# A change to a kernel

A Trainium2 kernel in raw Bass. Each change is traced through the code before it is run; then its result is given, and at the end why.

## The inputs

From the reference program:

~~~python
D_MODEL = 1024
BATCH = 1
SEQ = 512
DEPTH = 1
CHUNK = 64
Q_BLOCK = 128
FOX_HEADS = D_MODEL // 128
FOX_HD = 64
FOX_W = FOX_HEADS * FOX_HD
ML_HEADS = 4
ML_HD = D_MODEL // 8
ML_W = ML_HEADS * ML_HD
CONV_K = 4
N_MEM = 256
X_HEADS = 4
X_HD = D_MODEL // X_HEADS
D_FF = 4 * D_MODEL
N_BRANCH = 2
EPS = 1e-6
SPLIT_SIZES = (FOX_W, FOX_W, FOX_W, FOX_HEADS,
               2 * ML_W, ML_W, ML_W, ML_HEADS, ML_HEADS,
               N_BRANCH * D_MODEL)
IN_WIDTH = sum(SPLIT_SIZES)
SPLIT_POINTS = tuple(int(s) for s in np.cumsum(SPLIT_SIZES)[:-1])
kernel_name = "hybrid_fox_mlstm_gated_trunk"
_drawn_inputs = setup_inputs
def setup_inputs(seed: int = 0) -> dict:
    key = jax.random.key(seed)
    ks = jax.random.split(key, 32)
    f32 = jnp.float32
    def nrm(k, shape, fan_in):
        return jax.random.normal(k, shape, f32) * (fan_in ** -0.5)
    def gain(k, shape):
        return 1.0 + 0.02 * jax.random.normal(k, shape, f32)
    return {
        "x": jax.random.normal(ks[0], (BATCH, SEQ, D_MODEL), f32),
        "mem": jax.random.normal(ks[1], (BATCH, N_MEM, D_MODEL), f32),
        "norm_mix": gain(ks[2], (DEPTH, D_MODEL)),
        "norm_xattn": gain(ks[3], (DEPTH, D_MODEL)),
        "norm_mem": gain(ks[4], (DEPTH, D_MODEL)),
        "norm_mlp": gain(ks[5], (DEPTH, D_MODEL)),
        "w_in": nrm(ks[6], (DEPTH, D_MODEL, IN_WIDTH), D_MODEL),
        "b_fox_f": jax.random.uniform(ks[7], (DEPTH, FOX_HEADS), f32, 2.0, 5.0),
        "b_mlstm_i": 0.1 * jax.random.normal(ks[8], (DEPTH, ML_HEADS), f32),
        "b_mlstm_f": jax.random.uniform(ks[9], (DEPTH, ML_HEADS), f32, 3.0, 6.0),
        "b_gate": 0.01 * jax.random.normal(ks[10], (DEPTH, N_BRANCH * D_MODEL), f32),
        "conv_w": nrm(ks[11], (DEPTH, CONV_K, 2 * ML_W), CONV_K),
        "conv_b": 0.01 * jax.random.normal(ks[12], (DEPTH, 2 * ML_W), f32),
        "mlstm_norm": gain(ks[13], (DEPTH, ML_W)),
        "w_up_fox": nrm(ks[14], (DEPTH, FOX_W, D_MODEL), FOX_W),
        "w_up_mlstm": nrm(ks[15], (DEPTH, ML_W, D_MODEL), ML_W),
        "w_mix_out": nrm(ks[16], (DEPTH, D_MODEL, D_MODEL), D_MODEL),
        "w_xq": nrm(ks[17], (DEPTH, D_MODEL, D_MODEL), D_MODEL),
        "w_xkv": nrm(ks[18], (DEPTH, D_MODEL, 2 * D_MODEL), D_MODEL),
        "w_xo": nrm(ks[19], (DEPTH, D_MODEL, D_MODEL), D_MODEL),
        "w_mlp_in": nrm(ks[20], (DEPTH, D_MODEL, D_FF), D_MODEL),
        "w_mlp_out": nrm(ks[21], (DEPTH, D_FF, D_MODEL), D_FF),
        "norm_final": gain(ks[22], (D_MODEL,)),
    }
def setup_inputs(seed=0):
    import zlib
    import numpy as np
    out = dict(_drawn_inputs(seed))
    spreads = {}
    factors = {'norm_mix': 4.647,
     'norm_xattn': 8.0,
     'norm_mem': 8.0,
     'norm_mlp': 9.179,
     'b_mlstm_i': 64.0,
     'b_gate': 8.0,
     'conv_b': 24.327,
     'mlstm_norm': 8.0,
     'norm_final': 22.46}
    for name, (base, spread) in spreads.items():
        noise = np.random.default_rng([zlib.crc32(name.encode()), seed]).standard_normal(out[name].shape)
        drawn = base * np.exp(spread * noise) if base else spread * noise
        out[name] = __import__('jax').numpy.asarray(drawn.astype(out[name].dtype))
    for name, factor in factors.items():
        out[name] = (out[name] * factor).astype(out[name].dtype)
    return out
~~~

## The kernel

This version passes the check below. Parts that the changes do not touch are left out, as marked.

~~~python
from contextlib import ExitStack
import concourse.bass as bass
from concourse import mybir
F32 = mybir.dt.float32
F32R = mybir.dt.float32r
BF16 = mybir.dt.bfloat16
I32 = mybir.dt.int32
ALU = mybir.AluOpType
ACT = mybir.ActivationFunctionType
AX_X = mybir.AxisListType.X
P = 128
TOK = 512
NT = TOK // P
DM = 1024
KT = DM // P
FF = 4 * DM
MEM = 256
FOX_HEADS, FOX_HD = 8, 64
ML_HEADS, ML_HD = 4, 128
X_HEADS, X_HD = 4, 256
HALF_W = 512
CONV_K = 4
# ... lines 23 to 26 left out
C_MQ, C_MK, C_MV, C_MO, C_MI, C_GF, C_GM = 1544, 2056, 2568, 3080, 3592, 3600, 4624
# ... lines 28 to 34 stand in the diff
SUMMED = {1: (1, 0), 4: (2, 1), 2: (2, 0), 6: (3, 0)}
# ... lines 36 to 40 left out
KB = 1024
# ... lines 42 to 47 stand in the diff
        ("conv_q", "w_in", 0, KT, C_MQ, 4),
# ... lines 49 to 57 left out
        ("up_fox1", "w_up_fox", 0, 4, HALF_W, 4),
# ... lines 59 to 65 stand in the diff
        ("mem_v0", "w_xkv", 0, KT, DM, MEM // P),
# ... lines 67 to 81 left out
    return u
# ... lines 83 to 89 stand in the diff
        cs, groups = range(u[3] // 4), range(u[5])
# ... lines 91 to 93 left out
        if u[0] == "x_out0":
            halves += [(n, j, c, 0, TOK) for c in cs for j in (0, 1)]
            groups = groups[2:]
        if u[0] == "mlp_in0":
# ... lines 98 to 103 stand in the diff
HALVES = make_halves()
HALF_AT = {h[:3]: i for i, h in enumerate(HALVES)}
FIRST_HALF = {h[0]: i for i, h in reversed(list(enumerate(HALVES)))}
def group_end(n, j):
    return HALF_AT[(n, j, UNITS[n][3] // 4 - 1)] + 1
def kind(n):
    return UNITS[n][0].rstrip("0123456789")
def order(n):
    return int(UNITS[n][0][len(kind(n)):] or 0)
def by_tokens(n):
    return kind(n) in ("fox_v", "ml_v", "mix", "mem_v", "x_out", "mlp_last")
def in_products(n):
    return UNITS[n][3] > KT
# ... lines 117 to 120 left out
    buf, sums = 1, 0
    for n, (name, w, row0, nk, col0, _) in enumerate(UNITS):
        n_buf = STAGES if name.startswith("mlp") else 2
        pair = SLAB0[n] // 2
# ... lines 125 to 149 left out
LOTS, LOT_OF, FREED, SUM_NO = make_lots()
# ... lines 151 to 157 left out
def make_steps():
    steps = []
    at = {}
    def before(h, *what):
        at.setdefault(h, ([], []))[0].extend(what)
    def after(h, *what):
# ... lines 164 to 174 stand in the diff
    before(first("fox_k") - 2, ("gate_turn", 0))
# ... lines 176 to 212 left out
    for m in range(4):
# ... lines 214 to 224 stand in the diff
            after(group_end(n - 1, i) - 1, ("norm_first", n0 + i))
            after(g, ("norm", n0 + i))
            after(g + (2 if i < NT - 1 else last), ("norm_turn", n0 + i), ("norm_split", n0 + i))
    for t in range(8):
# ... lines 229 to 236 stand in the diff
    hx = first("x_q1")
# ... lines 238 to 246 left out
    pairs = {}
    for pair in range(RING // 2, SLAB0[-1] // 2):
        f = free_after(pair)
        n = max(i for i in range(len(UNITS)) if SLAB0[i] <= 2 * pair)
# ... lines 251 to 257 stand in the diff
    for i, (n, j, c, *_) in enumerate(HALVES):
# ... lines 259 to 268 left out
        now = [p for p in pairs.get(i, []) if second(p)]
# ... lines 270 to 276 stand in the diff
            at_norm = [x[0] for x in rest].index("norm")
# ... lines 278 to 295 left out
    for step, n in steps:
# ... lines 297 to 300 left out
def trunk(nc, x, mem, norm_mix, norm_xattn, norm_mem, norm_mlp, w_in, b_fox_f, b_mlstm_i, b_mlstm_f,
# ... lines 302 to 305 left out
    steps = make_steps()
    with ExitStack() as ctx:
        def sem(name):
            return ctx.enter_context(nc.semaphore(name))
        def sb(name, shape, dt=F32):
            return ctx.enter_context(nc.sbuf_tensor(name, shape, dt))
        ident = sb("ident", [P, P])
        ident_b = sb("ident_b", [P, P], BF16)
        hide_b = sb("hide_b", [P, P], BF16)
        rows = FOX_HEADS + ML_HEADS
# ... lines 316 to 326 stand in the diff
        w16_both = sb("w16_both", [P, KT, 48], F32R)
# ... lines 328 to 344 left out
        def at(name, kb, shape, dt=F32):
            return nc.alloc_sbuf_tensor_at(name, shape, dt, offset=a0 + int(kb * KB))
        stage = [at(f"stage{i}", -73 + 8 * i, [P, LOT, HALF_W]) for i in range(STAGES)]
        prob_b = at("prob_b", -57, [P, 2, TOK])
        decay = at("decay", -53, [P, P * NT * (NT + 1) // 2], F32R)
        w_hi, w_lo = at("w_hi", -48, [P, RING, HALF_W], F32R), at("w_lo", -24, [P, RING, HALF_W], F32R)
        A1 = 96
        act1_hi, act1_lo = at("act1_hi", A1, [P, KT, TOK], F32R), at("act1_lo", A1 + 16, [P, KT, TOK], F32R)
        fq_hi, fk_hi = at("fq_hi", 0, [P, PAIRS, TOK], F32R), at("fk_hi", 8, [P, PAIRS, TOK], F32R)
        fq_lo, fk_lo = at("fq_lo", 70.5, [P, PAIRS, TOK], F32R), at("fk_lo", 78.5, [P, PAIRS, TOK], F32R)
        fox_v = at("fox_v", 16, [P, NT, HALF_W])
# ... lines 356 to 361 left out
        conv_u = at("conv_u", 58, [P, 2, TOK + 16])
# ... lines 363 to 372 left out
# ... lines 373 to 379 stand in the diff
        act2_hi, act2_lo = at("act2_hi", 0, [P, KT, TOK], F32R), at("act2_lo", 16, [P, KT, TOK], F32R)
        mem_k = at("mem_k", 32, [P, KT, MEM])
# ... lines 382 to 388 stand in the diff
# ... lines 389 to 391 left out
        p1, p5, p6, p7 = (at(f"p{i}", kb, [P, 2, HALF_W]) for i, kb in ((1, 72), (5, 76), (6, 80), (7, 88)))
# ... lines 393 to 404 stand in the diff
        s_lot = [sem(f"s_lot{i}") for i in range(STAGES)]
        s_first = [sem("s_first0"), sem("s_first1")]
        s_high = sem("s_high")
        s_low = sem("s_low")
        s_wsum = sem("s_wsum")
        s_fold, s_combined = sem("s_fold"), sem("s_combined")
        s_half = sem("s_half")
        s_taken = [sem("s_taken0"), sem("s_taken1")]
        s_squares, s_scaled, s_nturn = sem("s_squares"), sem("s_scaled"), sem("s_nturn")
        s_nhigh, s_nlow = sem("s_nhigh"), sem("s_nlow")
# ... lines 415 to 427 left out
        s_mturn, s_mgate, s_ymh, s_yml = sem("s_mturn"), sem("s_mgate"), sem("s_ymh"), sem("s_yml")
        s_conv_u = sem("s_conv_u")
        s_acc, s_tanh, s_silu = sem("s_acc"), sem("s_tanh"), sem("s_silu")
        s_merged, s_merh, s_merl = sem("s_merged"), sem("s_merh"), sem("s_merl")
# ... lines 432 to 434 left out
        s_first_sum, s_root = sem("s_first_sum"), sem("s_root")
# ... lines 436 to 440 left out
        def taken(eng, g):
            eng.wait_ge(s_taken[g % 2], g // 2 + 1)
        def group_done(eng, g):
            n = max(i for i in range(len(UNITS)) if GROUP0[i] <= g)
            eng.wait_ge(s_half, group_end(n, g - GROUP0[n]))
# ... lines 446 to 451 left out
        def stage_pair(pair):
            lot, e, _ = LOT_OF[pair]
            return stage[LOTS[lot][3]][:, 2 * e:2 * e + 2, :]
# ... lines 455 to 458 left out
        def x_bank(h, d):
# ... lines 460 to 492 stand in the diff
                if half is None:
                    src = weights[w][row0 + LOT * P * c:row0 + LOT * P * (c + 1), col0:col0 + HALF_W]\
# ... lines 495 to 498 left out
                if buf in held:
# ... lines 500 to 513 stand in the diff
                    for v in (conv_w.rearrange("j (c p) -> (j c) p", p=P), conv_b.rearrange("(c p) -> c p", p=P),
                              b_gate.rearrange("(c p) -> c p", p=P), mlstm_norm.rearrange("(c p) -> c p", p=P)):
                        sp.dma_start(param_rows[row:row + v.shape[0], :], v).then_inc(s_param, 16)
# ... lines 517 to 524 left out
        def _(pool):
            n = 0
            def fill(ins):
                nonlocal n
                ins.then_inc(s_const, 1)
# ... lines 530 to 535 stand in the diff
            fill(pool.memset(beyond[:], -1.0))
# ... lines 537 to 549 stand in the diff
                                    pattern=[[1, P]], channel_multiplier=-1))
# ... lines 551 to 568 left out
            small(bias16[:, 0:8], b_fox_f.partition_broadcast(P))
# ... lines 570 to 588 stand in the diff
            def copy(dst, src, **k):
                return act.activation(dst, src, ACT.Copy, **k)
# ... lines 591 to 598 stand in the diff
                if f >= 0:
                    act.wait_ge(s_half, f + 1)
                r = (2 * pair) % RING
                copy(w_hi[:, r:r + 2, :], stage_pair(pair)).then_inc(s_high, 1)
            def take(g):
# ... lines 604 to 610 stand in the diff
                    act.activation(fq_hi[:, j, :], b[:], ACT.Copy, scale=FOX_HD ** -0.5).then_inc(s_qhigh, 1)
                elif k == "fox_k":
                    copy(fk_hi[:, j, :], b[:]).then_inc(s_qhigh, 1)
                elif k == "fox_v":
                    copy(fox_v[:, j, :], b[:]).then_inc(free, 1)
                elif k == "ml_v":
                    copy(ml_v[:, j, :], b[:]).then_inc(free, 1)
# ... lines 618 to 624 stand in the diff
# ... lines 625 to 631 left out
                elif k in ("gate_fox", "gate_ml"):
# ... lines 633 to 638 left out
# ... lines 639 to 650 stand in the diff
                    act.activation(ff[:, t, :], b[:], ACT.Relu).then_inc(free, 1)
# ... lines 652 to 655 left out
                    copy(act2_hi[:, t, toks], ff[:, t, toks]).then_inc(s_ah, 1)
# ... lines 657 to 668 stand in the diff
                    act.wait_ge(s_scaled, 2 * (n - 1 if n < n_norm else n_norm))
                if 2 <= n < n_norm:
                    act.wait_ge(s_nturn, 2 * (n - 1))
# ... lines 672 to 682 stand in the diff
                if stage_no == 1:
                    act.wait_ge(s_score, X0 + N_X)
# ... lines 685 to 691 stand in the diff
            def result_half(n):
                act.wait_ge(s_root, n - n_norm + 1)
                act.activation(result[:, n % 2, 0:HALF_W], norm_source(n)[:, 0:HALF_W], ACT.Copy,
                               scale=stat[:, n % 2, 2:3]).then_inc(s_result[0], 1)
            for step, n in steps:
# ... lines 697 to 702 left out
                elif step == "norm_scale" and n >= n_norm:
# ... lines 704 to 709 stand in the diff
                        copy(norm_target(n, b)[0],
# ... lines 711 to 719 left out
                elif step == "conv_tanh":
                    act.wait_ge(s_acc, n + 1)
# ... lines 722 to 727 stand in the diff
                    act.activation(soft16[:, 1], soft16[:, 0], ACT.Exp, scale=-1.0).then_inc(s_gexp, 1)
# ... lines 729 to 798 left out
        def _(dve):
# ... lines 800 to 804 left out
            def inverse_root(dst, half, tmp, known=None):
                link(dve.tensor_scalar(dst.bitcast(I32), half.bitcast(I32), -0.5, SEED, ALU.mult, ALU.add))
                for trip in range(3):
                    if dst.shape[1] == 1:
                        link(dve.scalar_tensor_tensor(tmp, dst, half, dst, ALU.mult, ALU.mult))
                    else:
                        link(dve.tensor_tensor(tmp, dst, dst, ALU.mult))
                        link(dve.tensor_tensor(tmp, tmp, half, ALU.mult))
                    ins = dve.scalar_tensor_tensor(dst, tmp, 1.5, dst, ALU.add, ALU.mult)
                    if trip == 2 and known:
                        ins.then_inc(s_root, 1)
                        dve.wait_ge(s_root, known)
                    else:
                        link(ins)
# ... lines 819 to 826 stand in the diff
                lot, e, q = LOT_OF[pair]
# ... lines 828 to 882 left out
            def take(g):
                n = max(i for i in range(len(UNITS)) if GROUP0[i] <= g)
                j, k, b = g - GROUP0[n], kind(n), bank[g % 2]
                free = s_taken[g % 2]
                if k == "fox_q":
                    dve.wait_ge(s_qhigh, j + 1)
                    dve.scalar_tensor_tensor(fq_lo[:, j, :], b[:], FOX_HD ** -0.5, fq_hi[:, j, :].bitcast(F32),
                                             ALU.mult, ALU.subtract).then_inc(free, 1)
                elif k == "fox_k":
# ... lines 892 to 910 left out
                elif k == "up_ml":
# ... lines 912 to 914 left out
                    dve.scalar_tensor_tensor(gate_m[:, j, :], gate_m[:, j, :], 1.0, b[:], ALU.add, ALU.mult)\
                       .then_inc(free, 1)
                    taken(dve, g)
# ... lines 918 to 923 stand in the diff
# ... lines 924 to 943 left out
# ... lines 944 to 959 stand in the diff
# ... lines 960 to 971 left out
            for step, n in steps:
# ... lines 973 to 986 left out
                elif step == "norm_root":
# ... lines 988 to 993 stand in the diff
# ... lines 994 to 1112 left out
        def _(pe):
# ... lines 1114 to 1119 left out
            def source_ready(n, k, end):
# ... lines 1121 to 1128 left out
                    pe.wait_ge(s_ol, k + 1)
# ... lines 1130 to 1136 stand in the diff
            def half(i):
                n, j, c, col, end = HALVES[i]
                nk, g, name = UNITS[n][3], GROUP0[n] + j, kind(n)
                hi, lo = sources.get(name, (act1_hi, act1_lo))
                if c == 0 and g >= 2:
                    taken(pe, g - 2)
                dst = bank[g % 2][:, col:end]
                for k in range(4 * c, 4 * c + 4):
                    slab = SLAB0[n] + k
                    r = slab % RING
                    if name == "fox_v":
                        pe.wait_ge(s_nlow, 2 * j + 1 + k // 4)
                    if j == 0:
                        if k % 2 == 0:
                            pe.wait_ge(s_low, slab // 2 + 1)
                        if name != "fox_v":
                            source_ready(n, k, end)
                    if by_tokens(n):
                        still = [(a[:, k, P * j:P * j + P]) for a in (hi, hi, lo)]
                        moving = [(w[:, r, :]) for w in (w_hi, w_lo, w_hi)]
                    else:
                        still = [(w[:, r, P * j:P * j + P]) for w in (w_hi, w_hi, w_lo)]
                        moving = [(a[:, k, col:end]) for a in (hi, lo, hi)]
                    for q in range(3):
# ... lines 1161 to 1166 stand in the diff
                dst = two[1 + (PRODUCTS * r + q) % 3][:, m, :]
# ... lines 1168 to 1170 left out
                for u in range(4):
# ... lines 1172 to 1187 left out
                    for g, (s, w) in enumerate(((hi, w_hi), (hi, w_lo), (lo, w_hi))):
                        ins = pe.matmul(dst, s, w[:, slab % RING, :], start=(u == 0 and g == 0),
# ... lines 1190 to 1199 stand in the diff
                        k = 4 * b + q
                        ins = pe.transpose(bank[2 + 2 * (n % 2) + b][:, P * q:P * q + P],
                                           scaled[:, n % 2, P * k:P * k + P], ident[:])
                    ins.then_inc(s_nturn, 1)
# ... lines 1204 to 1209 stand in the diff
                        pe.matmul(bank[6][0:16, :], w16_both[:, k, 0:16], act1_lo[:, k, :], start=False, stop=False)
# ... lines 1211 to 1292 left out
            def x_scores(t):
                h, i = (t - X0) // NT, t % NT
                if i == 0:
# ... lines 1296 to 1302 stand in the diff
                                    mem_k[:, 2 * h + d, :], start=(d == 0), stop=(d == 1))
                ins.then_inc(s_score, 1)
# ... lines 1305 to 1349 left out
            pe.wait_ge(s_const, 1)
            for _ in range(WARM_UP):
# ... lines 1352 to 1362 stand in the diff
                    gates()
# ... lines 1364 to 1385 left out
# ... lines 1386 to 1392 stand in the diff
def kernel(**inputs):
# ... lines 1394 to 1398 left out
    for name in _INS:
# ... lines 1400 to 1403 left out
        args.append(nc.dram_tensor(f"in_{name}", a.shape, F32, kind="ExternalInput").ap())
    args.append(nc.dram_tensor("out_0", (TOK, DM), F32, kind="ExternalOutput").ap())
# ... lines 1406 to 1408 left out
~~~

## The check

Each version is built for the chip and then run in the instruction-level simulator with its race detector on. The run must end, and the outputs must be finite and agree with the reference within bounds. A version can fail by a data race, a semaphore race, a deadlock, NaN or inf, wrong values, a read of memory that it has not written, or a refusal by the build. The simulator fills memory that was never written with NaN and refuses most reads of bytes that still belong to an earlier tile.

## Change 1, to the kernel above

~~~diff
--- before.py
+++ after.py
@@ -28,7 +28,7 @@
 RING = 12
 LOT = 4
 STAGES = 3
-WARM_UP = 20
+WARM_UP = 12
 LAST = FF // DM - 1
 PRODUCTS = 7
 PRODUCT = ((0, 0), (1, 0), (2, 0), (4, 2), (3, 1), (5, 3), (6, 0))
@@ -42,6 +42,7 @@
 ALIGN = 512
 def make_units():
     u = [
+        ("mem_k0", "w_xkv", 0, KT, 0, 4),
         ("fox_v", "w_in", 0, KT, C_FV, NT),
         ("fox_q", "w_in", 0, KT, C_FQ, 4),
         ("fox_k", "w_in", 0, KT, C_FK, 4),
@@ -59,7 +60,6 @@
         ("up_ml1", "w_up_mlstm", 0, 4, HALF_W, 4),
         ("mix0", "w_mix_out", 0, KT, 0, NT),
         ("mix1", "w_mix_out", 0, KT, HALF_W, NT),
-        ("mem_k0", "w_xkv", 0, KT, 0, 4),
         ("mem_k1", "w_xkv", 0, KT, HALF_W, 4),
         ("x_q0", "w_xq", 0, KT, 0, 4),
         ("x_q1", "w_xq", 0, KT, HALF_W, 4),
@@ -83,7 +83,7 @@
 UNITS = make_units()
 UNIT = {u[0]: n for n, u in enumerate(UNITS)}
 SLAB0 = [sum(u[3] for u in UNITS[:n]) for n in range(len(UNITS) + 1)]
-GROUP0 = [sum(u[5] for u in UNITS[:n] if u[3] <= KT) for n in range(len(UNITS) + 1)]
+GROUP0 = [sum(u[5] for u in UNITS[1:n] if u[3] <= KT) for n in range(len(UNITS) + 1)]
 def make_halves():
     halves = []
     for n, u in enumerate(UNITS):
@@ -98,6 +98,9 @@
             halves += [(n, j, c, 0, TOK - P) for j in (0, 1) for c in cs]
             halves += [(n, j, c, TOK - P, TOK) for j in (0, 1) for c in cs]
             groups = groups[2:]
+        if n == 0:
+            halves += [(n, j, c, 0, MEM) for c in cs for j in groups]
+            continue
         width = MEM if u[0].startswith("mem_k") else TOK
         halves += [(n, j, c, 0, width) for j in groups for c in cs]
     return halves
@@ -164,11 +167,20 @@
         at.setdefault(h, ([], []))[1].extend(what)
     def first(name):
         return FIRST_HALF[UNIT[name]]
-    steps += [("norm", 0), ("split_weights", 0), ("norm_turn", 0), ("norm_split", 0), ("split_weights", 1),
-              ("norm", 1), ("split_weights", 2), ("norm_root", 1), ("split_weights", 3), ("norm_scale", 1)]
-    after(1, ("norm_turn", 1), ("norm_split", 1), ("norm", 2))
-    after(2, ("norm_turn", 2), ("norm_split", 2), ("norm", 3))
-    after(4, ("norm_turn", 3), ("norm_split", 3), ("split_weights", 4), ("split_weights", 5))
+    steps += [("mem_gains", 0), ("mem_turn", 0), ("mem_split", 0), ("split_weights", 0), ("mem_split", 1),
+              ("mem_turn", 1), ("mem_split", 2), ("mem_split", 3)]
+    after(0, ("split_weights", 1), ("mem_turn", 2), ("mem_split", 4), ("mem_split", 5))
+    after(1, ("split_weights", 2), ("mem_turn", 3), ("mem_split", 6), ("mem_split", 7))
+    after(2, ("split_weights", 3), ("norm", 0))
+    before(3, ("mem_squares", 0), ("mem_squares", 1))
+    after(3, ("split_weights", 4), ("split_weights", 5))
+    before(7, ("norm_turn", 0), ("norm_split", 0), ("norm", 1))
+    after(7, ("norm_root", 1), ("norm_scale", 1))
+    after(first("fox_v"), ("mem_root", 0))
+    after(first("fox_v") + 1, ("norm_turn", 1), ("norm_split", 1), ("norm", 2))
+    after(first("fox_v") + 2, ("mem_factors", 0), ("mem_keys", 0))
+    after(first("fox_v") + 3, ("norm_turn", 2), ("norm_split", 2), ("norm", 3))
+    after(first("fox_v") + 5, ("norm_turn", 3), ("norm_split", 3))
     before(first("fox_q") + 2, ("parameters", 0))
     before(first("fox_q") + 4, ("gates", 0))
     after(first("fox_q") + 4, ("gate_rows", 0))
@@ -214,11 +226,7 @@
         after(first("up_fox1") + m, ("merge_split", m))
     for m in range(4, KT):
         after(first("up_ml1") + m - 4, ("merge_split", m))
-    h = first("mix0")
-    for i in range(MEM // P):
-        after(h + 2 * i + 2, ("norm", NT + i))
-        after(h + 2 * i + 4, ("norm_turn", NT + i), ("norm_split", NT + i))
-    for unit, n0, last in (("mix1", NT + 2, 5), ("x_out1", 2 * NT + 2, 3)):
+    for unit, n0, last in (("mix1", NT, 5), ("x_out1", 2 * NT, 3)):
         n = UNIT[unit]
         for i in range(NT):
             g = group_end(n, i) - 1
@@ -229,8 +237,8 @@
         after(first(f"mlp_in{2 * LAST}") + 2 + t, ("combine", t))
     n = UNIT["mlp_last1"]
     for i in range(NT):
-        after(group_end(n - 1, i) - 1, ("norm_first", 3 * NT + 2 + i))
-        after(group_end(n, i) - 1, ("norm", 3 * NT + 2 + i))
+        after(group_end(n - 1, i) - 1, ("norm_first", 3 * NT + i))
+        after(group_end(n, i) - 1, ("norm", 3 * NT + i))
     for v in range(4 * LAST):
         n, j = UNIT[f"mlp_in{v // 2}"], 2 * (v % 2) + 1
         after(group_end(n, j) - 1 + (1 if v % 4 < 3 else 0), ("act_sums", v))
@@ -251,7 +259,8 @@
         c = (2 * pair - SLAB0[n]) // 4
         need = HALF_AT[(n, 0, c)] if in_products(n) else FIRST_HALF[n] + c
         early = in_products(n) and c == 1
-        pairs.setdefault(f if early else max(f, min(f + 1, need - 2)), []).append(pair)
+        at_half = f if early else max(f, min(f + 1, need - 2))
+        pairs.setdefault(max(at_half, FIRST_HALF[1] - 1), []).append(pair)
     def second(p):
         n = unit_of(2 * p)
         return ((2 * p - SLAB0[n]) // 4 if kind(n).startswith("mlp") else p // 2) % 2 == 1
@@ -270,7 +279,7 @@
         apart = [p for p in now if SLAB0[UNIT["mlp_in0"]] <= 2 * p < SLAB0[UNIT["mlp_in0"] + 1]]
         steps += [("high_weights" if p in apart else "split_weights", p) for p in now]
         steps += [x for x in soon if x[0] == "split_weights"]
-        if c == UNITS[n][3] // 4 - 1 and HALF_AT[(n, j, c)] == i:
+        if n > 0 and c == UNITS[n][3] // 4 - 1 and HALF_AT[(n, j, c)] == i:
             steps.append(("take", GROUP0[n] + j))
         rest = [x for x in a if x not in soon]
         if apart:
@@ -316,11 +325,11 @@
         pick = sb("pick", [P, rows], F32R)
         pick_row = sb("pick_row", [P, 16])
         n_param = CONV_K * KT + KT + 2 * KT + ML_HEADS
-        param_rows = sb("param_rows", [n_param, P])
         param = sb("param", [P, n_param])
         conv_taps = param[:, 0:CONV_K * KT].rearrange("p (j c) -> p c j", j=CONV_K)
         conv_bias = param[:, CONV_K * KT:CONV_K * KT + KT]
         gate_bias = param[:, CONV_K * KT + KT:CONV_K * KT + 3 * KT]
+        mem_gain, mem_stat = sb("mem_gain", [P, KT]), sb("mem_stat", [P, 4, MEM // P])
         ml_gain = param[:, CONV_K * KT + 3 * KT:n_param]
         bias16 = sb("bias16", [P, 16])
         gate16 = sb("gate16", [P, NT, 16])
@@ -373,7 +382,11 @@
         beyond = at("beyond", 87, [P, P])
         minus1 = at("minus1", 87.5, [P, P])
         ones = at("ones", 88, [P, P])
-        x_tok = at("x_tok", 24, [P, NT, DM])
+        gain_rows, param_rows = at("gain_rows", 84, [KT, P]), at("param_rows", 84.5, [n_param, P])
+        mem_tok, mem_square = at("mem_tok", 0, [P, MEM // P, DM]), at("mem_square", 16, [P, MEM // P, DM])
+        mem_diag = at("mem_diag", 85, [P, MEM // P, P])
+        mem_factor = at("mem_factor", 128, [P, MEM])
+        x_tok = at("x_tok", 40, [P, NT, DM])
         scaled = at("scaled", 72, [P, 2, DM])
         row_a = at("row_a", 80, [P, DM])
         row_b = at("row_b", 92, [P, DM])
@@ -382,7 +395,6 @@
         h_tok = at("h_tok", 40, [P, NT, DM])
         mem_hi, mem_lo = at("mem_hi", 56, [P, KT, MEM], F32R), at("mem_lo", 64, [P, KT, MEM], F32R)
         mem_v = at("mem_v", 84, [P, MEM // P, DM])
-        mem_tok = at("mem_tok", 86.5, [P, MEM // P, DM])
         x_prob = at("x_prob", 72, [P, 2, MEM])
         x_q = at("x_q", A1, [P, KT, TOK])
         x_prob_t = at("x_prob_t", A1 + 16, [P, X_HEADS, MEM // P, TOK])
@@ -393,12 +405,21 @@
         square = at("square", A1, [P, 2, DM])
         mix_square = at("mix_square", 0, [P, HALF_W])
         result = at("result", A1 + 8, [P, 2, DM])
+        kept_hi = nc.dram_tensor("kept_hi", (P, KT, MEM), F32).ap()
+        kept_lo = nc.dram_tensor("kept_lo", (P, KT, MEM), F32).ap()
+        kept_k = nc.dram_tensor("kept_k", (P, 4, MEM), F32).ap()
         two = [ctx.enter_context(nc.psum_tensor(f"bank{2 * i}", [P, 2, 512], F32)) for i in range(4)]
         bank = [two[i // 2][:, i % 2, :] for i in range(8)]
         s_xt = [sem(f"s_x{i}") for i in range(NT)]
         s_small = sem("s_small")
         s_const = sem("s_const")
-        s_mem = sem("s_mem")
+        s_mem = [sem("s_mem0"), sem("s_mem1")]
+        s_gains, s_gain = sem("s_gains"), sem("s_gain")
+        s_gainturn, s_memturn, s_memhigh, s_memlow = sem("s_gainturn"), sem("s_memturn"), sem("s_memhigh"), sem("s_memlow")
+        s_memsquares, s_memdiag = sem("s_memsquares"), sem("s_memdiag")
+        s_memrows, s_memfactor, s_memkeys = sem("s_memrows"), sem("s_memfactor"), sem("s_memkeys")
+        s_kept, s_back, s_pad = sem("s_kept"), sem("s_back"), sem("s_pad")
+        s_slab, s_slabhigh, s_slablow = sem("s_slab"), sem("s_slabhigh"), sem("s_slablow")
         s_residual = sem("s_residual")
         s_row_x, s_row_a, s_row_b = sem("s_row_x"), sem("s_row_a"), sem("s_row_b")
         s_param, s_pturned = sem("s_param"), sem("s_pturned")
@@ -460,33 +481,29 @@
             return bank[(6 if h < X_HEADS - 1 else 2) + d]
         def decay_at(i):
             return P * i * (i + 1) // 2
-        n_norm = 3 * NT + 2
+        n_norm = 3 * NT
+        def mem_turned(k):
+            return bank[2 + k // 2][:, MEM * (k % 2):MEM * (k % 2) + MEM]
+        def mem_product(j):
+            return bank[6 + j // 2][:, MEM * (j % 2):MEM * (j % 2) + MEM]
         def norm_source(n):
-            if n < NT:
-                return x_tok[:, n, :]
-            if n < NT + 2:
-                return mem_tok[:, n - NT, :]
-            return h_tok[:, (n - NT - 2) % NT, :]
+            return x_tok[:, n, :] if n < NT else h_tok[:, n % NT, :]
         def norm_gains(n):
-            return ((row_a, s_row_x, 1), (row_a, s_row_a, 1), (row_b, s_row_b, 1), (row_a, s_row_a, 2),
-                    (row_b, s_row_b, 2))[0 if n < NT else 1 if n < NT + 2 else 2 + (n - NT - 2) // NT]
+            return ((row_a, s_row_x, 1), (row_b, s_row_b, 1), (row_a, s_row_a, 1), (row_b, s_row_b, 2))[n // NT]
         def norm_target(n, b):
-            ks = slice(4 * b, 4 * b + 4)
-            if n < NT:
-                return act1_hi[:, ks, P * n:P * n + P], act1_lo[:, ks, P * n:P * n + P]
-            if n < NT + 2:
-                i = n - NT
-                return mem_hi[:, ks, P * i:P * i + P], mem_lo[:, ks, P * i:P * i + P]
-            i = (n - NT - 2) % NT
-            if n < 2 * NT + 2:
-                return act2_hi[:, ks, P * i:P * i + P], act2_lo[:, ks, P * i:P * i + P]
-            return act1_hi[:, ks, P * i:P * i + P], act1_lo[:, ks, P * i:P * i + P]
+            ks, i = slice(4 * b, 4 * b + 4), n % NT
+            hi, lo = (act2_hi, act2_lo) if n // NT == 1 else (act1_hi, act1_lo)
+            return hi[:, ks, P * i:P * i + P], lo[:, ks, P * i:P * i + P]
         @block.sync
         def _(sp):
             def load_x(i):
                 sp.dma_start(x_tok[:, i, :], x[P * i:P * i + P, :]).then_inc(s_xt[i], 16)
-            load_x(0)
-            sp.dma_start(row_a[:], norm_mix.partition_broadcast(P)).then_inc(s_row_x, 16)
+            def load_mem(c):
+                cols = slice(HALF_W * c, HALF_W * (c + 1))
+                sp.dma_start(mem_tok[:, :, cols], mem.rearrange("(i p) n -> p i n", p=P)[:, :, cols])\
+                  .then_inc(s_mem[c], 16)
+            load_mem(0)
+            sp.dma_start(gain_rows[:], norm_mem.rearrange("(k p) -> k p", p=P)).then_inc(s_gains, 16)
             held = {}
             for lot, (n, c, half, buf) in enumerate(LOTS):
                 _, w, row0, nk, col0, _ = UNITS[n]
@@ -500,14 +517,22 @@
                     what, count = FREED[held[buf]]
                     sp.wait_ge(s_low if what == "low" else s_wsum, count)
                 held[buf] = lot
-                if lot < 2:
+                if lot == 0:
+                    sp.dma_start(stage[buf][:, 0:1, :], src[:, 0:1, :]).then_inc(s_slab, 16)
+                    sp.dma_start(stage[buf][:, 1:2, :], src[:, 1:2, :]).then_inc(s_first[0], 16)
+                    load_mem(1)
+                    sp.dma_start(stage[buf][:, 2:4, :], src[:, 2:4, :]).then_inc(s_lot[buf], 16)
+                elif lot == 1:
                     sp.dma_start(stage[buf][:, 0:2, :], src[:, 0:2, :]).then_inc(s_first[lot], 16)
+                    load_x(0)
                     sp.dma_start(stage[buf][:, 2:4, :], src[:, 2:4, :]).then_inc(s_lot[buf], 16)
                 else:
                     sp.dma_start(stage[buf][:], src).then_inc(s_lot[buf], 16)
-                if lot == 0:
+                if lot == 1:
+                    sp.dma_start(row_a[:], norm_mix.partition_broadcast(P)).then_inc(s_row_x, 16)
+                if lot == 2:
                     load_x(1)
-                if lot == 1:
+                if lot == 3:
                     load_x(2)
                     load_x(3)
                     row = 0
@@ -530,6 +555,10 @@
                 n += 1
             fill(pool.memset(ones[:], 1.0))
             fill(pool.memset(ident[:], 0.0))
+            pool.wait_ge(s_const, n)
+            fill(pool.affine_select(out=ident[:], in_=ident[:], compare_op=ALU.not_equal, fill=1.0, base=0,
+                                    pattern=[[-1, P]], channel_multiplier=1))
+            assert n == N_IDENT
             fill(pool.memset(ident_b[:], 0.0))
             fill(pool.memset(hide_b[:], 0.0))
             fill(pool.memset(upto[:], 1.0))
@@ -537,13 +566,11 @@
             fill(pool.memset(minus1[:], -1.0))
             fill(pool.memset(pick_row[:], 0.0))
             fill(pool.memset(decay[:].bitcast(F32), 0.0))
-            fill(pool.memset(conv_u[:], 0.0))
             fill(pool.memset(enter[:], 0.0))
             fill(pool.memset(w16_both[:].bitcast(F32), 0.0))
             pool.wait_ge(s_const, n)
-            for m in (ident, ident_b):
-                fill(pool.affine_select(out=m[:], in_=m[:], compare_op=ALU.not_equal, fill=1.0, base=0,
-                                        pattern=[[-1, P]], channel_multiplier=1))
+            fill(pool.affine_select(out=ident_b[:], in_=ident_b[:], compare_op=ALU.not_equal, fill=1.0, base=0,
+                                    pattern=[[-1, P]], channel_multiplier=1))
             fill(pool.affine_select(out=hide_b[:], in_=hide_b[:], compare_op=ALU.is_ge, fill=HIDE, base=0,
                                     pattern=[[-1, P]], channel_multiplier=1))
             fill(pool.affine_select(out=upto[:], in_=upto[:], compare_op=ALU.is_ge, fill=0.0, base=0,
@@ -570,19 +597,26 @@
             small(bias16[:, 8:12], b_mlstm_f.partition_broadcast(P))
             small(bias16[:, 12:16], b_mlstm_i.partition_broadcast(P))
             assert n_small == N_SMALL
+            pool.wait_ge(s_memhigh, KT)
+            pool.dma_start(kept_hi, mem_hi[:].bitcast(F32)).then_inc(s_kept, 16)
+            pool.wait_ge(s_memlow, KT)
+            pool.dma_start(kept_lo, mem_lo[:].bitcast(F32)).then_inc(s_kept, 16)
+            pool.wait_ge(s_memkeys, 4)
+            pool.dma_start(kept_k, mem_k[:, 0:4, :]).then_inc(s_kept, 16)
+            pool.wait_ge(s_kept, 16 * 3)
+            pool.memset(conv_u[:, :, 0:CONV_K - 1], 0.0).then_inc(s_pad, 1)
             pool.wait_ge(s_value, X0)
             pool.wait_ge(s_hm, ML_HEADS)
             pool.dma_start(h_tok[:], x.rearrange("(i p) n -> p i n", p=P)).then_inc(s_residual, 16)
-            pool.wait_ge(s_yml, ML_HEADS)
-            pool.dma_start(mem_tok[:], mem.rearrange("(i p) n -> p i n", p=P)).then_inc(s_mem, 16)
-            pool.wait_ge(s_merl, KT)
             def load_row(row, gains, s):
                 pool.dma_start(row[:], gains.partition_broadcast(P)).then_inc(s, 16)
-            load_row(row_a, norm_mem, s_row_a)
-            pool.wait_ge(s_scaled, 2 * (NT + 2))
+            pool.wait_ge(s_merl, KT)
             load_row(row_b, norm_xattn, s_row_b)
+            pool.dma_start(mem_hi[:].bitcast(F32), kept_hi).then_inc(s_back, 16)
+            pool.dma_start(mem_lo[:].bitcast(F32), kept_lo).then_inc(s_back, 16)
+            pool.dma_start(mem_k[:, 0:4, :], kept_k).then_inc(s_back, 16)
             load_row(row_a, norm_mlp, s_row_a)
-            pool.wait_ge(s_scaled, 2 * (2 * NT + 2))
+            pool.wait_ge(s_scaled, 2 * 2 * NT)
             load_row(row_b, norm_final, s_row_b)
         @block.scalar
         def _(act):
@@ -591,8 +625,14 @@
             def high_weights(pair):
                 if pair in SUM_NO:
                     act.wait_ge(s_wsum, SUM_NO[pair])
-                elif pair in (0, 2):
-                    act.wait_ge(s_first[pair // 2], 16)
+                elif pair == 0:
+                    act.wait_ge(s_slab, 16)
+                    copy(w_hi[:, 0:1, :], stage_pair(0)[:, 0:1, :]).then_inc(s_slabhigh, 1)
+                    act.wait_ge(s_first[0], 16)
+                    copy(w_hi[:, 1:2, :], stage_pair(0)[:, 1:2, :]).then_inc(s_high, 1)
+                    return
+                elif pair == 2:
+                    act.wait_ge(s_first[1], 16)
                 else:
                     lot_landed(act, LOT_OF[pair][0])
                 f = free_after(pair)
@@ -604,7 +644,7 @@
                 n = max(i for i in range(len(UNITS)) if GROUP0[i] <= g)
                 j, k, b = g - GROUP0[n], kind(n), bank[g % 2]
                 free = s_taken[g % 2]
-                if k in ("up_fox", "up_ml", "mix", "x_out", "mlp_last"):
+                if k in ("up_fox", "up_ml", "mix", "mem_k", "x_out", "mlp_last"):
                     return
                 group_done(act, g)
                 if k == "fox_q":
@@ -618,7 +658,7 @@
                 elif k in ("conv_q", "conv_k"):
                     c = j + (4 if k == "conv_k" else 0)
                     if c == 0:
-                        act.wait_ge(s_const, N_CONST)
+                        act.wait_ge(s_pad, 1)
                     if c >= 2:
                         act.wait_ge(s_acc, c - 1)
                     copy(conv_u[:, c % 2, 3:3 + TOK], b[:]).then_inc(s_conv_u, 1)
@@ -639,12 +679,11 @@
                     col = t + (KT if k == "gate_ml" else 0)
                     act.wait_ge(s_prep, 1)
                     act.activation(dst, b[:], ACT.Tanh, scale=0.5, bias=gate_bias[:, col:col + 1]).then_inc(free, 1)
-                elif k == "mem_k":
-                    copy(mem_k[:, 4 * order(n) + j, :], b[:, 0:MEM]).then_inc(free, 1)
                 elif k == "x_q":
                     act.activation(x_q[:, 4 * order(n) + j, :], b[:], ACT.Copy, scale=X_HD ** -0.5).then_inc(free, 1)
                 elif k == "mem_v":
-                    copy(mem_v[:, j, HALF_W * order(n):HALF_W * (order(n) + 1)], b[:]).then_inc(free, 1)
+                    copy(mem_v[:, j, HALF_W * order(n):HALF_W * (order(n) + 1)], b[:], scale=mem_stat[:, 2, j:j + 1])\
+                        .then_inc(free, 1)
                 elif k == "mlp_in":
                     a = 4 * order(n) + j
                     t = a % KT
@@ -657,12 +696,10 @@
             def norm(n):
                 if n < NT:
                     act.wait_ge(s_xt[n], 16)
-                elif n < NT + 2:
-                    act.wait_ge(s_mem, 16)
                 else:
-                    i = (n - NT - 2) % NT
+                    i = n % NT
                     if n < n_norm:
-                        taken(act, GROUP0[UNIT[("mix1", "x_out1")[(n - NT - 2) // NT]]] + i)
+                        taken(act, GROUP0[UNIT[("mix1", "x_out1")[n // NT - 1]]] + i)
                     else:
                         taken(act, GROUP0[UNIT["mlp_last1"]] + i)
                 if 2 <= n < n_norm + 2:
@@ -672,11 +709,11 @@
                 if n >= n_norm + 2:
                     act.wait_ge(s_out[n % 2], 32 * ((n - n_norm) // 2))
                 junk = scaled if n < n_norm else square
-                c = slice(0 if n < NT + 2 else HALF_W, DM)
+                c = slice(0 if n < NT else HALF_W, DM)
                 act.activation(junk[:, n % 2, c], norm_source(n)[:, c], ACT.Square, accum_out=stat[:, n % 2, 0:1])\
                     .then_inc(s_squares, 1)
             def norm_first(n):
-                stage_no, i = (n - NT - 2) // NT, (n - NT - 2) % NT
+                stage_no, i = n // NT - 1, n % NT
                 taken(act, GROUP0[UNIT[("mix0", "x_out0", "mlp_last0")[stage_no]]] + i)
                 if stage_no > 0:
                     act.wait_ge(s_scaled, 2 * (n - NT + 1))
@@ -685,7 +722,7 @@
                 elif stage_no == 2:
                     unit_done(act, f"mlp_in{2 * LAST + 1}")
                 if i > 0:
-                    act.wait_ge(s_first_sum, n - NT - 2)
+                    act.wait_ge(s_first_sum, n - NT)
                 act.activation((mix_square[:], x_q[:, 0, :], square[:, 0, 0:HALF_W])[stage_no],
                                norm_source(n)[:, 0:HALF_W], ACT.Square, accum_out=first_sum[:, i:i + 1])\
                     .then_inc(s_first_sum, 1)
@@ -704,6 +741,22 @@
                     result_half(n)
                 elif step == "norm":
                     norm(n)
+                elif step == "mem_gains":
+                    act.wait_ge(s_gainturn, 1)
+                    copy(mem_gain[:], bank[1][:, 0:KT]).then_inc(s_gain, 1)
+                elif step == "mem_split":
+                    act.wait_ge(s_memturn, n // 2 + 1)
+                    if n == 0:
+                        act.wait_ge(s_gain, 1)
+                    copy(mem_hi[:, n, :], mem_turned(n), scale=mem_gain[:, n:n + 1]).then_inc(s_memhigh, 1)
+                elif step == "mem_squares":
+                    for s in s_mem:
+                        act.wait_ge(s, 16)
+                    act.activation(mem_square[:, n, :], mem_tok[:, n, :], ACT.Square, accum_out=mem_stat[:, 0, n:n + 1])\
+                        .then_inc(s_memsquares, 1)
+                elif step == "mem_factors":
+                    act.wait_ge(s_memrows, 1)
+                    copy(mem_factor[:], bank[5][:, 0:MEM]).then_inc(s_memfactor, 1)
                 elif step == "norm_split":
                     for b in range(2):
                         act.wait_ge(s_nturn, 2 * n + b + 1)
@@ -722,6 +775,7 @@
                     act.activation(conv_th[:, n % 2, :], conv_acc[:, n % 2, :], ACT.Tanh).then_inc(s_tanh, 1)
                 elif step == "gate_rows":
                     act.wait_ge(s_gate, 1)
+                    act.wait_ge(s_pad, 1)
                     copy(gate_rows[:], bank[6][0:48, :]).then_inc(s_grows, 1)
                 elif step == "gate_turn":
                     act.wait_ge(s_gabs, 1)
@@ -819,8 +873,16 @@
             def half_mean_square(half, squares, width):
                 link(dve.tensor_scalar(half, squares, -0.5 / width, -0.5 * EPS, ALU.mult, ALU.add))
             def low_weights(pair):
+                r = (2 * pair) % RING
+                if pair == 0:
+                    dve.wait_ge(s_slabhigh, 1)
+                    dve.tensor_tensor(w_lo[:, 0:1, :], stage_pair(0)[:, 0:1, :], w_hi[:, 0:1, :].bitcast(F32),
+                                      ALU.subtract).then_inc(s_slablow, 1)
+                    dve.wait_ge(s_high, 1)
+                    dve.tensor_tensor(w_lo[:, 1:2, :], stage_pair(0)[:, 1:2, :], w_hi[:, 1:2, :].bitcast(F32),
+                                      ALU.subtract).then_inc(s_low, 1)
+                    return
                 dve.wait_ge(s_high, pair + 1)
-                r = (2 * pair) % RING
                 dve.tensor_tensor(w_lo[:, r:r + 2, :], stage_pair(pair), w_hi[:, r:r + 2, :].bitcast(F32),
                                   ALU.subtract).then_inc(s_low, 1)
             def weight_sum(pair):
@@ -918,6 +980,9 @@
                     taken(dve, GROUP0[UNIT[f"up_fox{order(n)}"]] + j)
                     dve.tensor_tensor(gate_f[:, t, :], gate_f[:, t, :], gate_m[:, j, :], ALU.add)\
                        .then_inc(s_merged, 1)
+                elif k == "mem_k":
+                    group_done(dve, g)
+                    dve.tensor_tensor(mem_k[:, 4 + j, :], b[:, 0:MEM], mem_factor[:], ALU.mult).then_inc(free, 1)
                 elif k in ("mix", "x_out", "mlp_last"):
                     group_done(dve, g)
                     c = order(n)
@@ -944,16 +1009,16 @@
             def norm_root(n):
                 st = stat[:, n % 2, :]
                 dve.wait_ge(s_squares, n + 1)
-                if n < NT + 2:
+                if n < NT:
                     half_mean_square(st[:, 3:4], st[:, 0:1], DM)
                 else:
-                    i = (n - NT - 2) % NT
+                    i = n % NT
                     link(dve.scalar_tensor_tensor(st[:, 3:4], st[:, 0:1], -0.5 / DM, first_mean[:, i:i + 1],
                                                   ALU.mult, ALU.add))
                 inverse_root(st[:, 2:3], st[:, 3:4], st[:, 4:5], n - n_norm + 1 if n >= n_norm else None)
             def norm_first(n):
-                i = (n - NT - 2) % NT
-                dve.wait_ge(s_first_sum, n - NT - 1)
+                i = n % NT
+                dve.wait_ge(s_first_sum, n - NT + 1)
                 half_mean_square(first_mean[:, i:i + 1], first_sum[:, i:i + 1], DM)
                 if n >= n_norm:
                     row, s_row, loads = norm_gains(n)
@@ -988,6 +1053,22 @@
                     norm_root(n)
                 elif step == "norm_scale":
                     norm_scale(n)
+                elif step == "mem_split":
+                    dve.wait_ge(s_memhigh, n + 1)
+                    dve.scalar_tensor_tensor(mem_lo[:, n, :], mem_turned(n), mem_gain[:, n:n + 1],
+                                             mem_hi[:, n, :].bitcast(F32), ALU.mult, ALU.subtract).then_inc(s_memlow, 1)
+                elif step == "mem_root":
+                    dve.wait_ge(s_memsquares, MEM // P)
+                    half_mean_square(mem_stat[:, 1, :], mem_stat[:, 0, :], DM)
+                    inverse_root(mem_stat[:, 2, :], mem_stat[:, 1, :], mem_stat[:, 3, :])
+                    for i in range(MEM // P):
+                        dve.tensor_scalar(mem_diag[:, i, :], ident[:], mem_stat[:, 2, i:i + 1], None, ALU.mult)\
+                           .then_inc(s_memdiag, 1)
+                elif step == "mem_keys":
+                    dve.wait_ge(s_half, KT)
+                    dve.wait_ge(s_memfactor, 1)
+                    for j in range(4):
+                        dve.tensor_tensor(mem_k[:, j, :], mem_product(j), mem_factor[:], ALU.mult).then_inc(s_memkeys, 1)
                 elif step == "norm_split":
                     for b in range(2):
                         hi, lo = norm_target(n, b)
@@ -1130,7 +1211,10 @@
                 elif name == "mlp_last":
                     pe.wait_ge(s_al, KT * LAST + k + 1)
                 elif k % 4 == 0:
-                    tiles = {"mem_k": NT + 2, "mem_v": NT + 2, "x_q": 2 * NT + 2, "mlp_in": n_norm}.get(name, NT)
+                    if name in ("mem_k", "mem_v"):
+                        pe.wait_ge(s_back, 16 * 3)
+                        return
+                    tiles = {"x_q": 2 * NT, "mlp_in": n_norm}.get(name, NT)
                     if name == "mlp_in" and end < TOK:
                         tiles -= 1
                     pe.wait_ge(s_nlow, 2 * tiles - 1 + k // 4)
@@ -1161,6 +1245,26 @@
                         ins = pe.matmul(dst, still[q], moving[q], start=(k == 0 and q == 0),
                                         stop=(k == nk - 1 and q == 2))
                 ins.then_inc(s_half, 1)
+            def mem_products(k):
+                pe.wait_ge(s_memlow, k + 1)
+                if k == 0:
+                    pe.wait_ge(s_slablow, 1)
+                elif k % 2 == 0 or k == 1:
+                    pe.wait_ge(s_low, k // 2 + 1)
+                for j in range(4):
+                    cols = slice(P * j, P * j + P)
+                    for q, (s, a) in enumerate(((w_hi, mem_hi), (w_hi, mem_lo), (w_lo, mem_hi))):
+                        ins = pe.matmul(mem_product(j), s[:, k, cols], a[:, k, :], start=(k == 0 and q == 0),
+                                        stop=(k == KT - 1 and q == 2))
+                ins.then_inc(s_half, 1)
+            def mem_turn(b):
+                if b == 0:
+                    pe.wait_ge(s_const, N_IDENT)
+                pe.wait_ge(s_mem[b // 2], 16)
+                for k in (2 * b, 2 * b + 1):
+                    for i in range(MEM // P):
+                        ins = pe.transpose(mem_turned(k)[:, P * i:P * i + P], mem_tok[:, i, P * k:P * k + P], ident[:])
+                ins.then_inc(s_memturn, 1)
             def product(i):
                 n, m, q, *_ = HALVES[i]
                 r, what = order(n), PRODUCT[q][0]
@@ -1190,10 +1294,12 @@
                                         stop=(u == 3 and g == 2))
                 ins.then_inc(s_half, 1)
             def norm_turn(n):
-                if n == 0:
-                    pe.wait_ge(s_const, N_CONST)
+                if n < 2:
+                    pe.wait_ge(s_memlow, 4 * n + 4)
                 if n >= 2:
                     pe.wait_ge(s_nlow, 2 * (n - 1))
+                if n == 3:
+                    pe.wait_ge(s_memfactor, 1)
                 for b in range(2):
                     pe.wait_ge(s_scaled, 2 * n + b + 1)
                     for q in range(4):
@@ -1204,6 +1310,7 @@
             def gates():
                 pe.wait_ge(s_w16, 1)
                 pe.wait_ge(s_nlow, 2 * NT)
+                pe.wait_ge(s_const, N_CONST)
                 pe.wait_ge(s_prep, 1)
                 for k in range(KT):
                     if k == KT - 1:
@@ -1296,7 +1403,7 @@
                     n = UNIT[f"x_q{h // 2}"]
                     taken(pe, GROUP0[n] + 2 * (h % 2) + 1)
                     taken(pe, GROUP0[n] + 2 * (h % 2))
-                    pe.wait_ge(s_nlow, 2 * (2 * NT + 2))
+                    pe.wait_ge(s_nlow, 2 * 2 * NT)
                 pe.wait_ge(s_exp, t - 1)
                 for d in range(2):
                     ins = pe.matmul(bank[2 + t % 2][:, 0:MEM], x_q[:, 2 * h + d, P * i:P * i + P],
@@ -1352,11 +1459,29 @@
                 pe.matmul(bank[7][:, 0:P], ones[:], ones[:], start=True, stop=True)
             for step, n in steps:
                 if step == "half":
-                    product(n) if in_products(HALVES[n][0]) else half(n)
+                    if HALVES[n][0] == 0:
+                        mem_products(n)
+                    elif in_products(HALVES[n][0]):
+                        product(n)
+                    else:
+                        half(n)
+                elif step == "mem_gains":
+                    pe.wait_ge(s_const, N_IDENT)
+                    pe.wait_ge(s_gains, 16)
+                    pe.transpose(bank[1][:, 0:KT], gain_rows[:], ident[0:KT, 0:KT]).then_inc(s_gainturn, 1)
+                elif step == "mem_turn":
+                    mem_turn(n)
+                elif step == "mem_factors":
+                    pe.wait_ge(s_memdiag, MEM // P)
+                    pe.wait_ge(s_nlow, 2 * 2)
+                    for i in range(MEM // P):
+                        ins = pe.matmul(bank[5][:, P * i:P * i + P], ones[:], mem_diag[:, i, :], start=True, stop=True)
+                    ins.then_inc(s_memrows, 1)
                 elif step == "norm_turn":
                     norm_turn(n)
                 elif step == "parameters":
                     pe.wait_ge(s_param, 16 * 4)
+                    pe.wait_ge(s_memkeys, 4)
                     pe.transpose(bank[6][:, 0:n_param], param_rows[:], ident[0:n_param, 0:n_param])\
                       .then_inc(s_pturned, 1)
                 elif step == "gates":
@@ -1386,7 +1511,8 @@
                 elif step == "x_values":
                     x_values(n)
 N_SMALL = 6
-N_CONST = 22
+N_IDENT = 3
+N_CONST = 21
 _INS = ["x", "mem", "norm_mix", "norm_xattn", "norm_mem", "norm_mlp", "w_in", "b_fox_f", "b_mlstm_i",
         "b_mlstm_f", "b_gate", "conv_w", "conv_b", "mlstm_norm", "w_up_fox", "w_up_mlstm", "w_mix_out",
         "w_xq", "w_xkv", "w_xo", "w_mlp_in", "w_mlp_out", "norm_final"]
~~~

### Trace

1. Hunks in order.
- `WARM_UP` 20 → 12.
- `mem_k0` becomes unit 0; `GROUP0` skips it.
- Its halves run k-outer, `for c in cs for j in groups`, width 256.
- `make_steps`: new `mem_*` steps, moved norms, memory norms removed, norm indices shifted by 2.
- Weight pairs are clamped to `FIRST_HALF[1] - 1`; `take` needs `n > 0`.
- SBUF: `param_rows` 84.5 KB, `gain_rows` 84, `mem_tok` 0, `mem_square` 16, `mem_diag` 85, `mem_factor` 128, `x_tok` 40. `mem_hi` 56 and `mem_lo` 64 stay but are now used early.
- DRAM `kept_*`; new semaphores, among them `s_kept`, `s_back`, `s_pad`, `s_slab*`.
- sync: new load order, and lot 0 in three pieces.
- gpsimd: `ident` first, no full `conv_u` fill, save and reload of `mem_hi`, `mem_lo`, `mem_k`.
- scalar: split of slab 0, `s_pad` waits, mem steps, scaled `mem_v`.
- vector: the low parts, `mem_root`, `mem_keys`, `take` of `mem_k1`.
- tensor: `mem_products` (banks 6, 7), `mem_turn` (banks 2 to 5), `mem_factors` (bank 5), new waits.
- `N_IDENT` 3, `N_CONST` 21.

2. Constants. Two fills, then `pool.wait_ge(s_const, n)` with n = 2, then the select makes 3, so `assert n == N_IDENT` holds. One fill disappears (`conv_u`) and the selects keep their number: 22 − 1 = 21. Closed.

3. Start-up cycle? PE `mem_gains` needs `s_const` 3 and `s_gains` 16. PE `mem_turn(0)` needs `s_mem[0]` 16. ACT `mem_split(0)` needs `s_memturn` 1 and `s_gain` 1. DVE follows on `s_memhigh` 1. PE runs `mem_turn(1)` before half 0, then `mem_products(0)` waits `s_memlow` 1 and `s_slablow` 1, of which `s_slablow` comes from pair 0's first slab. `mem_turn(1)` stays in columns 0 to 511, so `load_mem(1)` is needed only at `mem_turn(2)`. `mem_products(3)` needs `s_memlow` 4 and `s_low` 2, both produced by earlier steps. Half 7 needs `s_low` 4; pair 3 is split after half 2. No cycle there.

4. Reuse of the transpose banks. `norm_turn(0)` writes banks 2 and 3 after `pe.wait_ge(s_memlow, 4 * n + 4)` = 4, when k = 0..3 are read. `norm_turn(1)` writes banks 4 and 5 after 8. `mem_factors` writes bank 5 after `s_nlow` 4, and `norm_turn(3)` waits `s_memfactor` 1. Closed by those waits. Bank 6 is next written at `parameters`, after `s_memkeys` 4. Closed.

5. Do ACT and DVE meet in one transpose bank? `mem_turned(0)` and `mem_turned(1)` are the halves of bank 2. After `s_memhigh` 1, DVE reads k = 0. ACT goes through `split_weights` 0 to `mem_split(1)`, which waits only `s_memturn` ≥ 1, already met, and reads bank 2. No wait on `s_memlow` stands between them. The Trainium skill's PSUM page says that two different engines on one bank and quadrant collide, reads against reads included, even at disjoint columns. This is a possible bank conflict on hardware; whether the two reads coincide depends on timing.

6. Accumulation in banks 6 and 7. `mem_product(0)` is bank 6 columns 0..255, `mem_product(1)` columns 256..511. At k = 0, j = 0 issues q = 0 with `start=True`, then two adds. Then j = 1 issues q = 0 with `start=True` in the same bank while j = 0's sum is still open. The PSUM page states that such a flag clears the written bits of the whole 2 KiB bank over the quadrants written. At k = 1, j = 0 has `start=False` on cleared bits, so it overwrites and k = 0's three products are lost. Columns of j = 1 keep theirs. Bank 7 repeats this: j = 2 loses k = 0, j = 3 does not. `mem_k[:, 0]` and `mem_k[:, 2]` therefore lack one eighth of the contraction. These are keys of heads 0 and 1, and the gains are enlarged eightfold, so the scores move strongly. Finite, wrong values follow if the run reaches the comparison.

7. The saves. Pool waits `s_memlow` 8, then issues `pool.dma_start(kept_lo, mem_lo[:].bitcast(F32))`. `mem_lo` is 8 × 256 × 4 = 8192 bytes at 64 KB: [64, 72). Who next writes those bytes? `fq_lo` is at 70.5 KB, and `fq_lo[:, 0, :]` is 2 KB: [70.5, 72.5). It covers 70.5 to 72, the second half of k = 6 and all of k = 7.

8. Is that write behind the save? The halves of `fox_q` group 0 are first + 0 and first + 1, so `take` follows half first + 1. ACT writes `fq_hi[:, 0, :]` after `group_done`. DVE then does `dve.wait_ge(s_qhigh, j + 1)` and writes `fq_lo`. Neither names `s_kept`.
The semaphore is new, so all its uses are in the diff: three increments and `pool.wait_ge(s_kept, 16 * 3)`. The following memset is the first to carry it on, as `s_pad`. `s_pad` is waited on by ACT at `conv_q` c = 0 and in `gate_rows`. `gate_rows` comes after half first("fox_q") + 4, later than the takes of groups 0 and 1.

9. Another route from the save to DVE? PE at `parameters` waits `s_memkeys` 4, raised by DVE, not by the save. `s_const` and the small loads precede the save on Pool; `s_residual` and later loads follow it. `s_memlow` orders only the save's start. A DMA's reads are known finished through its completion count, as the DMA page requires for dependent accesses. So the DMA read of `mem_lo` and the DVE write of `fq_lo[:, 0, :]` are unordered on every schedule. In time the DMA may long be done, but no wait says so.

10. Related overlaps. `conv_u` at 58 KB lies in `mem_hi` [56, 64): its pad memset follows `s_kept` 48 and ACT's copy follows `s_pad`. Closed. `mem_square` [16, 24) lies under `fox_v`, both written by ACT: the squares come before ACT's `split_weights` 4, whose low part the first `fox_v` half waits for (`s_low` 5), and ACT writes `fox_v` after `group_done`. `fq_hi` [0, 8) lies over `mem_tok`, whose PE reads precede the `s_half` count that ACT waits for. `fk_lo[:, 3]` [84.5, 86.5) covers `param_rows` and `mem_diag`, read by PE before the `fox_k` halves. Closed.

11. Reload. `kept_*` is read after `s_kept` 48 on the same queue, and PE waits `s_back` 48. Three DMAs and the full total; closed for the DRAM side.

12. Weighing. Two faults are certain by the printed lines: the unordered save of `mem_lo` against `fq_lo[:, 0, :]`, and the bits lost in banks 6 and 7. The bank 2 reads are a possible third. The wrong keys are computed earlier, but they may show only when outputs are compared, whereas a race is reported at the access during the run. The forecast is a data race first; wrong values are the alternative if the detector tolerates a DMA that has finished in time.

Verdict before the run: it fails with a data race (chance of passing: 5 in 100).

### Result

The version failed with a data race.

~~~text
PsumBankConflict: PSUM bank conflict (core 0): DVE READ(bank2) and the earlier Activation READ(bank2) both use PSUM bank 2, partitions 0-31, and nothing orders them: the earlier instruction is Activation instruction #5 and engine DVE is only synchronized with Activation instructions through #2.
Prior Instruction I-388 : ACT Activation wait:S[s_memturn]>=1 out=[dt.float32r@mem_hi_101_set+256:[[2048, 128], [1, 256]]] in=[dt.float32@bank2_set+256:[[1024, 128], [1, 256]], 0, dt.float32@mem_gain_set+1:[[8, 128], [1, 1]], 0] func=ActivationFunctionType.Copy  update:S[s_memhigh]++1
Current Instruction I-1889 : DVE TensorScalarPtr wait:S[s_memhigh]>=1 out=[dt.float32r@mem_lo_102_set:[[2048, 128], [1, 256]]] in=[dt.float32@bank2_set:[[1024, 128], [1, 256]], dt.float32@mem_gain_set:[[8, 128], [1, 1]], dt.float32@mem_hi_101_set:[[2048, 128], [1, 256]]] op0=AluOpType.mult reverse0=False op1=AluOpType.subtract reverse1=False apply_transpose=False is_tensor_scalar_addr=False is_scalar_tensor_tensor=True is_tensor_tensor_scan=False negate_second_output=False  update:S[s_memlow]++1
~~~

## Trying a fix

Step 5 found it: Activation #5, `mem_split(1)`, reads bank 2 columns 256 up; DVE's k = 0 read knows Activation only through #2. Odd splits must wait for `s_memlow`, which mends all four banks. Steps 6 and 9 name the other two slips, mended too.

~~~diff
--- before.py
+++ after.py
@@ -749,4 +749,6 @@
                     if n == 0:
                         act.wait_ge(s_gain, 1)
+                    if n % 2 == 1:
+                        act.wait_ge(s_memlow, n)
                     copy(mem_hi[:, n, :], mem_turned(n), scale=mem_gain[:, n:n + 1]).then_inc(s_memhigh, 1)
                 elif step == "mem_squares":
@@ -949,4 +951,6 @@
                 if k == "fox_q":
                     dve.wait_ge(s_qhigh, j + 1)
+                    if j == 0:
+                        dve.wait_ge(s_kept, 16 * 3)
                     dve.scalar_tensor_tensor(fq_lo[:, j, :], b[:], FOX_HD ** -0.5, fq_hi[:, j, :].bitcast(F32),
                                              ALU.mult, ALU.subtract).then_inc(free, 1)
@@ -1255,5 +1259,6 @@
                     cols = slice(P * j, P * j + P)
                     for q, (s, a) in enumerate(((w_hi, mem_hi), (w_hi, mem_lo), (w_lo, mem_hi))):
-                        ins = pe.matmul(mem_product(j), s[:, k, cols], a[:, k, :], start=(k == 0 and q == 0),
+                        ins = pe.matmul(mem_product(j), s[:, k, cols], a[:, k, :],
+                                        start=(k == 0 and q == 0 and j % 2 == 0),
                                         stop=(k == KT - 1 and q == 2))
                 ins.then_inc(s_half, 1)
~~~

DVE releases each bank before ACT reads its second half; it needs only the earlier `s_memhigh`, so no cycle arises. One start per bank leaves the odd product's bits clear, so its first matmul overwrites. The `s_kept` wait of 48 follows `mem_keys` on DVE, and puts the first `fq_lo` write behind all saves. The remaining risk is an overlap in left-out lines, above all around the reload, or a second fault there. Chance of passing: 77 in 100.

The patched version stopped with an error in the simulator.

~~~text
RuntimeError: I-4119: start=False matmul into bank6 outside an open accumulation group in that PSUM bank (none started, already stopped, or the data belongs to another group): missing start=True?
~~~

### A second try, on top of the first

The read conflict no longer shows, but the first patch's bank 6 and 7 part fell short. With `j % 2 == 0` in `start`, `mem_product(1)` never starts a group: it begins in columns 256 to 511 with `start=False`, and at k = 7 it goes on after `mem_product(0)` has issued `stop`. Either way the message's matmul into bank6 is outside an open group; the message does not tell which one I-4119 is. Two starts would lose sums, so each product needs a bank of its own. Banks 0 and 1 serve beside 6 and 7: only the gain transpose uses bank 1 earlier. `fox_v` soon writes both, before `mem_factor` exists. So DVE has to copy the raw products to `mem_k` after half 7, `fox_v` has to wait for that, and `mem_keys` scales in place.

~~~diff
--- before.py
+++ after.py
@@ -176,5 +176,5 @@
     after(3, ("split_weights", 4), ("split_weights", 5))
     before(7, ("norm_turn", 0), ("norm_split", 0), ("norm", 1))
-    after(7, ("norm_root", 1), ("norm_scale", 1))
+    after(7, ("mem_raw", 0), ("norm_root", 1), ("norm_scale", 1))
     after(first("fox_v"), ("mem_root", 0))
     after(first("fox_v") + 1, ("norm_turn", 1), ("norm_split", 1), ("norm", 2))
@@ -486,5 +486,5 @@
             return bank[2 + k // 2][:, MEM * (k % 2):MEM * (k % 2) + MEM]
         def mem_product(j):
-            return bank[6 + j // 2][:, MEM * (j % 2):MEM * (j % 2) + MEM]
+            return bank[(0, 1, 6, 7)[j]][:, 0:MEM]
         def norm_source(n):
             return x_tok[:, n, :] if n < NT else h_tok[:, n % NT, :]
@@ -602,5 +602,5 @@
             pool.wait_ge(s_memlow, KT)
             pool.dma_start(kept_lo, mem_lo[:].bitcast(F32)).then_inc(s_kept, 16)
-            pool.wait_ge(s_memkeys, 4)
+            pool.wait_ge(s_memkeys, 8)
             pool.dma_start(kept_k, mem_k[:, 0:4, :]).then_inc(s_kept, 16)
             pool.wait_ge(s_kept, 16 * 3)
@@ -1069,9 +1069,13 @@
                         dve.tensor_scalar(mem_diag[:, i, :], ident[:], mem_stat[:, 2, i:i + 1], None, ALU.mult)\
                            .then_inc(s_memdiag, 1)
+                elif step == "mem_raw":
+                    dve.wait_ge(s_half, KT)
+                    for j in range(4):
+                        dve.tensor_copy(mem_k[:, j, :], mem_product(j)).then_inc(s_memkeys, 1)
                 elif step == "mem_keys":
-                    dve.wait_ge(s_half, KT)
+                    dve.wait_ge(s_memkeys, 4)
                     dve.wait_ge(s_memfactor, 1)
                     for j in range(4):
-                        dve.tensor_tensor(mem_k[:, j, :], mem_product(j), mem_factor[:], ALU.mult).then_inc(s_memkeys, 1)
+                        dve.tensor_tensor(mem_k[:, j, :], mem_k[:, j, :], mem_factor[:], ALU.mult).then_inc(s_memkeys, 1)
                 elif step == "norm_split":
                     for b in range(2):
@@ -1229,4 +1233,6 @@
                 if c == 0 and g >= 2:
                     taken(pe, g - 2)
+                elif c == 0:
+                    pe.wait_ge(s_memkeys, 4)
                 dst = bank[g % 2][:, col:end]
                 for k in range(4 * c, 4 * c + 4):
@@ -1260,5 +1266,5 @@
                     for q, (s, a) in enumerate(((w_hi, mem_hi), (w_hi, mem_lo), (w_lo, mem_hi))):
                         ins = pe.matmul(mem_product(j), s[:, k, cols], a[:, k, :],
-                                        start=(k == 0 and q == 0 and j % 2 == 0),
+                                        start=(k == 0 and q == 0),
                                         stop=(k == KT - 1 and q == 2))
                 ins.then_inc(s_half, 1)
~~~

Each product now has one start and one stop in its own bank. The copies need only half 7, so the wait in `fox_v` closes no cycle. `s_memkeys` counts 4 copies and 4 scalings on DVE; the save waits for 8, while `parameters` needs only banks 6 and 7 emptied, which 4 shows. The risks left are an unprinted use of banks 0 or 1, and a later overlap around the reload that no run has reached. Chance of passing: 77 in 100.

The patched version passed the check.

The pass confirms the three mends together, none alone; the patched version was not run on a chip. It cures the conflict and keeps the k-outer stream.

"Each product needs a bank of its own" is false: with even-j starts the odd product finds its bits clear and overwrites its columns, so two products can share a bank on the chip. "Either way" is false too: at k = 0 `mem_product(0)` has a group open in bank 6. The first `stop` there comes at k = 7, j = 0, and j = 1 follows with `start=False`, so I-4119 most likely stands there; the message alone does not prove it. A `stop` only at odd j would be another mend.

`fox_v` gives up overlap with the raw copies.

## Why change 1 failed

The decisive rule stands on the Trainium skill's PSUM page: two different engines on one bank and quadrant at the same time conflict, even when both only read. Before the change, `norm_turn` gave each `b` a whole bank, so ACT's next copy read another bank while DVE read the first.

The first try's run adds a rule of the simulator, not of the chip: here it refused, as the message puts it, a `start=False` matmul outside an open accumulation group in that PSUM bank. The separate banks of the second patch answer that refusal; the sums that step 6 names were already kept by the first patch's single start per bank.

On a chip the reads can overlap; the PSUM page measures `PSUM_COLLISION` and wrong data then. That harm was not run.

The trace in hindsight. Step 5 found the reported pair, but step 12 put another race, `mem_lo` against `fq_lo`, ahead of it. False: step 12's "possible third"; no printed wait orders the reads, so for the check the fault is certain, and it was met first. Step 12's "wrong values are the alternative" is doubtful as well: the first try's message lists data that belongs to another group as a ground for refusal, so step 6's matmuls might have been refused before any comparison. That was not run.

Steps 6 to 9 agree with the printed code, but the first run stopped earlier, so neither fault was run. The patched version has neither: DVE waits for `s_kept` 48 before `fq_lo[:, 0, :]`, and each product has its own bank.

To carry over. Where two engines access one PSUM bank in the same quadrant, look for a wait that orders them; disjoint columns or read-only access do not clear it. In a split into high and low parts, check which bank the first engine reads next while the second is still reading.
